# A change to a kernel

A Trainium2 kernel in Tile for eight cores. Each change is traced through the code before it is run; then its result is given, and at the end why.

## The inputs

From the reference program:

~~~python
D_MODEL = 1024
BATCH = 1
SEQ = 256
DEPTH = 2
CHUNK = 64
MIX_WIDTH = D_MODEL
RWKV_HEADS = 8
RWKV_HEAD_DIM = 64
RWKV_WIDTH = RWKV_HEADS * RWKV_HEAD_DIM
DECAY_LORA = 64
ICL_LORA = 64
GATE_LORA = 128
RWKV_IN = 3 * RWKV_WIDTH + DECAY_LORA + ICL_LORA + GATE_LORA
RET_HEADS = 4
RET_QK_DIM = 64
RET_V_DIM = 128
RET_QK_WIDTH = RET_HEADS * RET_QK_DIM
RET_V_WIDTH = RET_HEADS * RET_V_DIM
RET_IN = 2 * RET_QK_WIDTH + 2 * RET_V_WIDTH
PROJ_WIDTH = RWKV_IN + RET_IN
D_FF = 2816
ROPE_BASE = 10000.0
NORM_EPS = 1e-6
LN_X_EPS = 64e-5
kernel_name = "hybrid_rwkv7_retnet_macaron_trunk"
_drawn_inputs = setup_float32
def setup_float32(seed: int = 0) -> dict:
    key = jax.random.key(0)
    ks = jax.random.split(key, 32)
    f32 = jnp.float32
    def nrm(k, shape, scale):
        return jax.random.normal(k, shape, f32) * scale
    decay_speed = -7.0 + 5.0 * jnp.linspace(0.0, 1.0, RWKV_WIDTH, dtype=f32) ** 0.85 + 0.5
    return {
        "x": nrm(ks[0], (BATCH, SEQ, D_MODEL), 1.0),
        "ffn1_norm": 1.0 + nrm(ks[1], (DEPTH, D_MODEL), 0.1),
        "ffn1_w_gate": nrm(ks[2], (DEPTH, D_MODEL, D_FF), D_MODEL ** -0.5),
        "ffn1_w_up": nrm(ks[3], (DEPTH, D_MODEL, D_FF), D_MODEL ** -0.5),
        "ffn1_w_down": nrm(ks[4], (DEPTH, D_FF, D_MODEL), D_FF ** -0.5),
        "mix_norm": 1.0 + nrm(ks[5], (DEPTH, D_MODEL), 0.1),
        "w_in": nrm(ks[6], (DEPTH, D_MODEL, PROJ_WIDTH), D_MODEL ** -0.5),
        "shift_mu": jax.random.uniform(ks[7], (DEPTH, RWKV_IN), f32),
        "w0": decay_speed[None, :] + nrm(ks[8], (DEPTH, RWKV_WIDTH), 0.1),
        "w_lora_up": nrm(ks[9], (DEPTH, DECAY_LORA, RWKV_WIDTH), 0.1),
        "a0": nrm(ks[10], (DEPTH, RWKV_WIDTH), 0.1),
        "a_lora_up": nrm(ks[11], (DEPTH, ICL_LORA, RWKV_WIDTH), 0.5 * ICL_LORA ** -0.5),
        "g_lora_up": nrm(ks[12], (DEPTH, GATE_LORA, RWKV_WIDTH), GATE_LORA ** -0.5),
        "k_k": 0.85 + nrm(ks[13], (DEPTH, RWKV_WIDTH), 0.05),
        "k_a": 1.0 + nrm(ks[14], (DEPTH, RWKV_WIDTH), 0.05),
        "r_k": nrm(ks[15], (DEPTH, RWKV_HEADS, RWKV_HEAD_DIM), 0.1),
        "ln_x_w": 1.0 + nrm(ks[16], (DEPTH, RWKV_WIDTH), 0.1),
        "ln_x_b": nrm(ks[17], (DEPTH, RWKV_WIDTH), 0.01),
        "w_out": nrm(ks[18], (DEPTH, MIX_WIDTH, D_MODEL), MIX_WIDTH ** -0.5),
        "ffn2_norm": 1.0 + nrm(ks[19], (DEPTH, D_MODEL), 0.1),
        "ffn2_w_gate": nrm(ks[20], (DEPTH, D_MODEL, D_FF), D_MODEL ** -0.5),
        "ffn2_w_up": nrm(ks[21], (DEPTH, D_MODEL, D_FF), D_MODEL ** -0.5),
        "ffn2_w_down": nrm(ks[22], (DEPTH, D_FF, D_MODEL), D_FF ** -0.5),
        "final_norm": 1.0 + nrm(ks[23], (D_MODEL,), 0.1),
    }
def setup_float32(seed=0):
    import zlib
    import numpy as np
    out = dict(_drawn_inputs(seed))
    spreads = {}
    factors = {'k_k': 3.041, 'ln_x_b': 8.0}
    for name, (base, spread) in spreads.items():
        noise = np.random.default_rng([zlib.crc32(name.encode()), seed]).standard_normal(out[name].shape)
        drawn = base * np.exp(spread * noise) if base else spread * noise
        out[name] = __import__('jax').numpy.asarray(drawn.astype(out[name].dtype))
    for name, factor in factors.items():
        out[name] = (out[name] * factor).astype(out[name].dtype)
    return out
def setup_inputs():
    return {k: jnp.asarray(v).astype(jnp.bfloat16) for k, v in setup_float32(0).items()}
~~~

## The kernel

This version passes the check below. Parts that the changes do not touch are left out, as marked.

~~~python
import math
import numpy as np
import ml_dtypes
import concourse.bass as bass
from concourse import mybir
BF = mybir.dt.bfloat16
F32 = mybir.dt.float32
A = mybir.AluOpType
AF = mybir.ActivationFunctionType
G = [list(range(8))]
AX = ("core_a", "core_b", "hbm")
CDEC = 0.5 * math.exp(-0.5)
def input_shard_spec():
    v = (None, AX)
    return {
        "ffn1_w_gate": (None, None, AX), "ffn1_w_up": (None, None, AX), "ffn1_w_down": (None, None, AX),
        "ffn2_w_gate": (None, None, AX), "ffn2_w_up": (None, None, AX), "ffn2_w_down": (None, None, AX),
        "w_out": (None, None, AX), "mix_norm": v, "ffn2_norm": v, "final_norm": (AX,),
        "w0": v, "a0": v, "k_k": v, "k_a": v, "ln_x_w": v, "ln_x_b": v, "r_k": (None, AX, None),
        "w_lora_up": (None, None, AX), "a_lora_up": (None, None, AX), "g_lora_up": (None, None, AX),
    }
def _consts():
# ... lines 23 to 78 left out
def kernel(tc, ins, outs):
    nc = tc.nc
    with (
        tc.sbuf_pool(name="sb", bufs=1) as sb,
        tc.sbuf_pool(name="tmp", bufs=1) as tp,
        tc.psum_pool(name="ps", bufs=1) as pp,
        nc.allow_low_precision(reason="bf16 operands, fp32 accumulation"),
        tc.manual_schedule(engines={mybir.EngineType.Activation, mybir.EngineType.PE, mybir.EngineType.DVE,
                                    mybir.EngineType.Pool}),
    ):
        Kern(tc, ins, outs, sb, tp, pp).run()
class Kern:
    def __init__(self, tc, ins, outs, sb, tp, pp):
        self.tc, self.nc, self.ins, self.outs = tc, tc.nc, ins, outs
        self.sb, self.tp, self.pp = sb, tp, pp
    def ps(self, name):
        return self.pp.tile([128, 512], F32, name=name, tag="ps", bufs=4)
    def pl(self, name):
        return self.pp.tile([128, 512], F32, name=name, tag="lw", bufs=4)
    def mm(self, out, lhsT, rhs, start=True, stop=True):
        return self.nc.tensor.matmul(out, lhsT=lhsT, rhs=rhs, start=start, stop=stop, skip_group_check=True)
    def act(self, out, in_, f, **kw):
        return self.nc.scalar.activation(out, in_, f, **kw)
    def tt(self, out, a, b, op=A.mult):
        return self.nc.vector.tensor_tensor(out, a, b, op=op)
    def ts(self, out, a, s1, s2=None, op0=A.mult, op1=None):
        if op1 is None:
            return self.nc.vector.tensor_scalar(out, a, s1, None, op0=op0)
        return self.nc.vector.tensor_scalar(out, a, s1, s2, op0=op0, op1=op1)
    def stt(self, out, a, s, b, op0, op1):
        return self.nc.vector.scalar_tensor_tensor(out, a, s, b, op0=op0, op1=op1)
    def run(self):
        nc, sb, ins = self.nc, self.sb, self.ins
        sy, ac, gp = nc.sync, nc.scalar, nc.gpsimd
# ... lines 113 to 116 left out
        xin = sb.tile([128, 2, 1024], BF, name="xin", tag="io")
        for h in range(2):
            sy.dma_start(out=xin[:, h, :], in_=ins["x"][0][h * 128:(h + 1) * 128, :])
        self.cst = sb.tile([128, big.shape[1]], BF, name="cst")
        ac.dma_start(out=self.cst[:, 0:128], in_=cdram[:, 0:128])
        g1r = sb.tile([8, 128], BF, name="g1r")
# ... lines 123 to 128 left out
        xo = sb.tile([128, 2, 128], BF, name="xo")
# ... lines 130 to 135 left out
        pr_ = sb.tile([24, 64], BF, name="prows")
# ... lines 137 to 139 left out
        gr = sb.tile([7, 128], BF, name="gr")
# ... lines 141 to 150 left out
        lwr = sb.tile([128, 2, 2, 128], BF, name="lwr")
# ... lines 152 to 156 left out
        self.glu = sb.tile([128, 2, 64], BF, name="glu")
        sm.append((self.glu[:], ins["g_lora_up"][:, :, :].rearrange("l k c -> k l c")))
        self.dec = sb.tile([128, 384], BF, name="dec")
# ... lines 160 to 170 left out
        self.fing = sb.tile([128, 128], BF, name="fing")
        self.chunk(self.dec[0:1, 0:1], self.dec[:], ddram[bass.ds(pid // 2, 1), :, :].rearrange("o p c -> (o p) c"))
        self.lq = self.lq[:6] + self.lq[-1:] + self.lq[6:-1]
        self.epsn = sb.tile([128, 1], F32, name="epsn")
        gp.memset(self.epsn[:], 1e-6)
        self.epsx = sb.tile([128, 1], F32, name="epsx")
        gp.memset(self.epsx[:], 64e-5)
        self.lnh = sb.tile([128, 1], F32, name="lnh")
        gp.memset(self.lnh[:], math.log(0.5))
        self.ones = sb.tile([128, 128], F32, name="ones")
        gp.memset(self.ones[:], 1.0)
        self.oneb = sb.tile([8, 128], BF, name="oneb")
        gp.memset(self.oneb[:], 1.0)
        self.xg = [sb.tile([128, 8, 258], BF, name=f"xg{i}") for i in range(3)]
        for t in self.xg:
            gp.memset(t[:, :, 0:2], 0.0)
        self.xg = self.xg + self.xg
        self.ssq = {i: sb.tile([8, 514], BF, name=f"ssq{i}") for i in (1, 4)}
        self.sst = {i: [sb.tile([128, 8, 1], F32, name=f"sst{i}{h}") for h in range(2)] for i in (2, 3, 5)}
        self.mhalf = sb.tile([128, 1], F32, name="mhalf")
        gp.memset(self.mhalf[:], -0.5)
        self.deferred = []
        self.s1 = [sb.tile([1, 514], BF, name=f"s1{i}") for i in range(2)]
        for t in self.s1:
            gp.memset(t[:], 0.0)
        self.hb = [[sb.tile([128, 3, 128], BF, name=f"hb{j}{h}") for h in range(2)] for j in range(2)]
# ... lines 197 to 199 left out
        self.hall = [[(sb.tile([128, 8, 256], BF, name=f"hall{i}_{h}a"), sb.tile([128, 8, 128], BF, name=f"hall{i}_{h}b"))
                      for h in range(2)] for i in range(2)]
        self.hall = self.hall + self.hall
        self.mxr = [sb.tile([128, 8, 128], BF, name=f"mxr{i}") for i in range(2)]
        self.mxw = [sb.tile([128, 8, 128], BF, name=f"mxw{i}") for i in range(2)]
        self.fin = [sb.tile([128, 8, 65], F32, name=f"fin{h}") for h in range(2)]
# ... lines 206 to 213 left out
        self.xhi = sb.tile([128, 256], BF, name="xhi")
        self.xlo = sb.tile([128, 256], BF, name="xlo")
        gp.memset(self.xlo[:], 0.0)
        self.RB = sb.tile([128, 257], F32, name="RB")
        self.RQ = sb.tile([128, 256], F32, name="RQ")
        self.RT = sb.tile([128, 129], F32, name="RT")
# ... lines 220 to 244 left out
    def prep(self, gr):
        nc, sb = self.nc, self.sb
        eye = self.c("eye")
        p = self.ps("pprm")
        self.mm(p[:, 0:7], gr[:], eye[0:7, 0:7])
        self.gs = sb.tile([128, 7], F32, name="gs")
        self.ts(self.gs[:], p[:, 0:7], 1.0)
        self.mugd = self.gs[:, 5:7]
        for i in (0, 1, 4):
            self.ts(self.gs[:, i:i + 1], self.gs[:, i:i + 1], 0.5)
    def prep2(self, pr_, lwr):
        nc, sb = self.nc, self.sb
# ... lines 257 to 260 left out
        self.vec = v = sb.tile([128, 12, 2], F32, name="vec")
        self.ts(v[:], p2[:, 0:24].rearrange("p (i l) -> p i l", l=2), 1.0)
        self.vd = sb.tile([128, 6, 2], F32, name="vd")
# ... lines 264 to 268 left out
        self.lw = sb.tile([128, 2, 3, 128], BF, name="lw")
        self.brk = sb.tile([128, 2, 128], BF, name="brk")
        self.cen = sb.tile([128, 2, 2, 128], BF, name="cen2")
# ... lines 272 to 279 left out
    def c(self, k):
        a, b = self.off[k]
        return self.cst[:, a:b]
    def chunk(self, gate, out, in_):
        def go(gated):
            if gated and gate is not None:
                self.nc.gpsimd.memset(gate, 0.0)
            self.nc.sync.dma_start(out=out, in_=in_)
        self.lq.append(go)
    def ld(self, n, gated=True):
        for _ in range(min(n, len(self.lq))):
            self.lq.pop(0)(gated)
    def load_gu(self, l, w, step=4):
        t = self.sb.tile([128, 8 * 704 + 64], BF, name=f"wgu{l}{w}", tag="wgu", bufs=2)
        v = t[:, 0:5632].rearrange("p (k c) -> p k c", k=8)
        self.nc.gpsimd.memset(t[:, 5632:], 0.0)
        for k in range(0, 8, step):
            for i, n in enumerate(("gate", "up")):
                src = self.ins[f"ffn{w}_w_{n}"][l].rearrange("(k p) c -> p k c", p=128)
                o = k * 704 + i * 352
                self.chunk(t[0:1, o:o + 1], v[:, k:k + step, i * 352:(i + 1) * 352], src[:, k:k + step, :])
        return t
    def load_wd(self, l, w):
        t = self.sb.tile([128, 8, 3, 128], BF, name=f"wd{l}{w}", tag="wd", bufs=2)
        src = self.ins[f"ffn{w}_w_down"][l].rearrange("(r j) c -> r j c", r=8)
        for r in (0, 4):
            self.chunk(t[0:1, r, 0, 0:1], t[0:117, r:r + 4].rearrange("p r b c -> p r (b c)"),
                       src[r:r + 4, 0:351, :].rearrange("r (p b) c -> p r (b c)", b=3))
        self.chunk(None, t[117:118, :, 0, :], src[:, 351:352, :].rearrange("r o c -> o r c"))
        return t
    def load_win(self, l):
        pid = self.pid
        t = self.sb.tile([128, 8, 768], BF, name=f"win{l}", tag="win", bufs=2)
        src = self.ins["w_in"][l].rearrange("(k p) c -> p k c", p=128)
        hd = pid // 2
        def dm(o, n, s):
            self.chunk(t[0:1, 0, o:o + 1], t[:, :, o:o + n], src[:, :, s])
# ... lines 317 to 325 left out
    def load_wo(self, l):
        w = self.sb.tile([128, 8, 128], BF, name=f"wow{l}", tag="wow", bufs=2)
        r = self.sb.tile([128, 8, 128], BF, name=f"wor{l}", tag="wor", bufs=2)
        src = self.ins["w_out"][l]
        for h in range(2):
            pr = slice(h * 64, h * 64 + 64)
            self.chunk(w[h * 64:h * 64 + 1, 0, 0:1], w[pr], src[0:512, :].rearrange("(r q) d -> q r d", q=64))
            self.chunk(r[h * 64:h * 64 + 1, 0, 0:1], r[pr], src[512:1024, :].rearrange("(r q) d -> q r d", q=64))
        return w, r
    def bcast(self, dst, src, pat):
        cc = self.cc
        sem = cc.sems[self.nsem]
        self.nsem += 1
        inc = cc.remote_dma_broadcast_einops(dst, src, remote_sem=sem, repeat=pat)
        cc.wait_inc(sem, inc, acquire=[dst])
    def startup(self, xin, xo, g1r):
        nc, sb = self.nc, self.sb
        ident = self.c("eye")
        g1f = sb.tile([128, 8], F32, name="g1f")
        wm = sb.tile([128, 256], BF, name="warm")
# ... lines 346 to 353 left out
        junk = sb.tile([128, 1024], BF, name="junk")
        ssqt = sb.tile([128, 2], F32, name="ssqt")
        xg = self.xg[0]
        for h in range(2):
            for j in range(2):
                p = self.pp.tile([128, 512], BF, name="pst", tag="ps", bufs=4)
# ... lines 360 to 373 left out
        for h in range(2):
            m = sb.tile([128, 1], F32, name=f"mean0{h}")
# ... lines 376 to 378 left out
    def own_x(self):
        p = self.pp.tile([128, 256], BF, name="pst", tag="ps", bufs=4)
        for h in range(2):
            self.nc.tensor.transpose(p[:, h * 128:(h + 1) * 128], self.xo[:, h, :], self.c("eye"))
        self.ts(self.xhi[:], p[:], 1.0)
    def norm_R(self, h, m):
        r = self.tp.tile([128, 1], F32, name=f"rst{h}")
        self.nc.gpsimd.tensor_tensor(r[:], m, self.mhalf[:], op=A.pow)
        d = self.tp.tile([128, 128], F32, name=f"dgr{h}")
        self.ts(d[:], self.c("eye"), r[:])
        p = self.ps("psR")
        self.mm(p[:, 0:128], self.ones[:, :], d[:])
        self.act(self.RB[:, 1 + h * 128:129 + h * 128], p[:, 0:128], AF.Copy)
    def sum_m(self, xi, h):
        m = self.tp.tile([128, 1], F32, name=f"msum{h}")
        self.nc.vector.reduce_sum(m[:], self.sst[xi][h][:], axis=mybir.AxisListType.XY)
        return m[:]
    def send_x(self, hs, ps, s, gi, xo):
# ... lines 397 to 399 left out
        for h, p in zip(hs, ps):
            xs = tp.tile([128, 128], BF, name=f"xs{h}")
            self.ts(xs[:], p, self.gs[:, gi:gi + 1])
            self.bcast(self.xg[xo][:, :, 2 + h * 128:130 + h * 128], xs[:], "R p c -> S p R c")
        for h, p in zip(hs, ps):
            sq = tp.tile([128, 128], BF, name=f"sq{h}")
            self.act(sq[:], p, AF.Square, scale=s)
            sqs.append(sq)
        def rest():
            for h, p, sq in zip(hs, ps, sqs):
                q = self.ps("psq")
                if to_ffn:
                    self.mm(q[:, 0:1], sq[:], self.c("onec"))
                    sm = tp.tile([128, 1], F32, name=f"smt{h}")
# ... lines 414 to 428 left out
    def run_deferred(self):
        d, self.deferred = self.deferred, []
        for fn in d:
            fn()
    def ffn(self, fi, wgu, wd, xi, xo, gi, first=False, last=False, prep=None, loads=0):
        nc, tp = self.nc, self.tp
        xg = self.xg[xi]
        MB = (118, 117, 117)
        w = lambda k, b, t: wgu[:, k * 704 + t * 352 + b:k * 704 + t * 352 + b + 382:3]
        def gu(p, b, h, t, k):
            self.mm(p[:, 0:128], w(k, b, t), xg[:, k, 2 + h * 128:130 + h * 128], start=(k == 0), stop=(k == 7))
        R = lambda M, h: self.RB[:M, 1 + h * 128:129 + h * 128]
        def ev1(p, b, h):
            M = MB[b]
            t1 = tp.tile([128, 128], BF, name="t1", bufs=3)
            self.tt(t1[:M], p[:M, 0:128], R(M, h))
            sl = tp.tile([128, 128], BF, name="sil", bufs=3)
            self.act(sl[:M], t1[:M], AF.Silu)
            return sl
        def ev2(p, sl, b, h):
            M = MB[b]
            rs = tp.tile([128, 128], F32, name="rs", bufs=2)
            self.tt(rs[:M], sl[:M], R(M, h))
            hb = self.hb[fi % 2][h]
            self.tt(hb[:M, b, :], p[:M, 0:128], rs[:M])
            if b == 1:
                self.bcast(self.hall[fi][h][0][:118], hb[:118, 0:2, :].rearrange("p b c -> p (b c)"), "R p c -> S p R c")
            elif b == 2:
                self.bcast(self.hall[fi][h][1][:117], hb[:117, 2, :], "R p c -> S p R c")
        PG, PU = [None] * 3, [None] * 3
# ... lines 459 to 485 left out
        GB, UB, SB = [None] * 3, [None] * 3, [None] * 3
        def gB(b):
            GB[b] = self.ps(f"pg{b}")
            for k in range(8):
                gu(GB[b], b, 1, 0, k)
        def uB(b):
            UB[b] = self.pl(f"pu{b}")
            for k in range(8):
                gu(UB[b], b, 1, 1, k)
# ... lines 495 to 515 left out
        for h in range(2):
            pd = self.ps(f"pd{h}")
            sl = slice(h * 128, h * 128 + 128)
            if first and h == 1:
                self.warm(20, pd)
            if not first:
                self.mm(pd[:, 0:128], self.c("eye2"), self.xhi[:, sl], start=True, stop=False)
                self.mm(pd[:, 0:128], self.c("eye2"), self.xlo[:, sl], start=False, stop=False)
            for b in range(3):
                M = MB[b]
# ... lines 526 to 533 left out
            if h == 0:
                pend = rest
            else:
                self.deferred.append(rest)
    def hsl(self, fi, h, b, M, r):
        a, c = self.hall[fi][h]
        return c[:M, r, :] if b == 2 else a[:M, r, b * 128:b * 128 + 128]
    def final(self, fi, wd):
        nc, tp, sb = self.nc, self.tp, self.sb
        for h in range(2):
            pd = self.pl(f"pd{h}")
            payf = sb.tile([128, 65], F32, name=f"pay{h}")
            pay = payf[:].bitcast(BF)
            sl = slice(h * 128, h * 128 + 128)
            self.mm(pd[:, 0:128], self.xhi[:, sl], self.c("eye2"), start=True, stop=False)
            self.mm(pd[:, 0:128], self.xlo[:, sl], self.c("eye2"), start=False, stop=False)
            for b in range(3):
                M = 118 if b == 0 else 117
                for r in range(8):
                    self.mm(pd[:, 0:128], self.hsl(fi, h, b, M, r), wd[:M, r, b, :], start=False,
                            stop=(b == 2 and r == 7))
            self.tt(pay[:, 0:128], pd[:, 0:128], self.fing[:])
            jk = tp.tile([128, 128], BF, name="jk")
            self.act(jk[:], pd[:, 0:128], AF.Square, scale=0.5, accum_out=payf[:, 64:65])
            self.bcast(self.fin[h][:], payf[:], "R p c -> S p R c")
        o = sb.tile([128, 2, 8, 128], BF, name="o", tag="io")
        for h in range(2):
            fv = self.fin[h][:].bitcast(BF)
            st = sb.tile([128, 1], F32, name=f"st{h}")
            nc.vector.reduce_sum(st[:], self.fin[h][:, :, 64:65], axis=mybir.AxisListType.XY)
            l2 = sb.tile([128, 1], F32, name=f"l2{h}")
            self.act(l2[:], st[:], AF.Ln, scale=1.0 / 1024, bias=self.epsn[:])
            rr = sb.tile([128, 1], F32, name=f"rr{h}")
            self.act(rr[:], l2[:], AF.Exp, scale=-0.5, bias=self.lnh[:])
            self.ts(o[:, h, 0:5, :], fv[:, 0:5, 0:128], rr[:])
            self.act(o[:, h, 5:8, :], fv[:, 5:8, 0:128], AF.Copy, scale=rr[:])
            nc.sync.dma_start(out=self.outs[0][0][h * 128:(h + 1) * 128, :],
                              in_=o[:, h].rearrange("p r c -> p (r c)"))
    def fill(self, n):
        while self.fq and n > 0:
            c, fn = self.fq.pop(0)
            fn()
            n -= c
    def warm(self, n, p=None):
        p = p if p is not None else self.wb
        for _ in range(n):
            self.mm(p[:, 384:512], self.wm[:, 0:128], self.wm[:, 0:128], start=False, stop=True)
    def mixer(self, l, win, wo, xi, xo, gi):
        nc, tp = self.nc, self.tp
        gp = nc.gpsimd
        xg = self.xg[xi]
        V = lambda i: self.vec[:, i, l:l + 1]
        VD = lambda i: self.vd[:, i, l:l + 1]
        wow, wor = wo
        f = lambda n, sh, dt=BF: tp.tile(sh, dt, name=n)
        HP = [slice(0, 64), slice(64, 128)]
        v2 = lambda t: t[:].rearrange("p (c t) -> p c t", c=2)
        eye64, lev, mg = self.c("eye64"), self.c("lev"), self.c("maskg")
        def proj(p, col, ks):
            for k in ks:
                for h in range(2):
                    self.mm(p[HP[h], 0:129], win[:, k, col:col + 64], xg[:, k, 1 + 128 * h:130 + 128 * h],
                            start=(k == 0), stop=(k == 7))
        def mulR(name, p):
            a = f("sa_" + name, [128, 129])
            self.tt(a[:], p[:, 0:129], self.RT[:])
            return a
        def shift(name, a, mu, eng=None):
            d = f("sd_" + name, [128, 128])
            (eng or nc.vector).tensor_tensor(d[:], a[:, 0:128], a[:, 1:129], op=A.subtract)
            s = f("ss_" + name, [128, 128])
            self.stt(s[:], d[:], mu, a[:, 1:129], A.mult, A.add)
            return s
        gau = f("gau", [128, 257])
        qku = f("qku", [128, 256])
        rv = f("rv", [128, 256])
        pgd = self.ps("pgdA")
        for k in range(8):
            self.mm(pgd[:, 0:129], win[:, k, 128:256], xg[:, k, 1:130], start=(k == 0), stop=(k == 7))
        self.run_deferred()
        self.ld(18 if l == 0 else 4)
        self.act(gau[:, 0:129], pgd[:, 0:129], AF.Copy)
        def retA():
            pqk = self.ps("pqkA")
            for k in range(8):
                self.mm(pqk[:, 0:128], win[:, k, 448:576], xg[:, k, 2:130], start=(k == 0), stop=(k == 7))
            prv = self.ps("prvA")
            for k in range(8):
                self.mm(prv[:, 0:128], xg[:, k, 2:130], win[:, k, 576:704], start=(k == 0), stop=(k == 7))
            self.act(qku[:, 0:128], pqk[:, 0:128], AF.Copy)
            self.act(rv[:, 0:128], prv[:, 0:128], AF.Copy)
        if l == 1:
            retA()
        if self.p2:
            self.p2()
        p_wd = self.pl("p_wd")
        proj(p_wd, 0, range(0, 3))
        pR = self.ps("psR")
# ... lines 632 to 637 left out
        lnt = f("lnt", [128, 129], F32)
        self.act(lnt[:], pR[:, 0:129], AF.Ln, scale=1.0 / 1024, bias=self.epsn[:])
        self.act(self.RT[:], lnt[:], AF.Exp, scale=-0.5)
        nc.scalar.preload_act_table_set("exp_and_others")
        p_k = self.pl("p_k")
        proj(p_k, 320, range(8))
        a_wd = mulR("wd", p_wd)
        s_wd = shift("wd", a_wd, V(7))
        tw = f("tw", [128, 128])
        self.act(tw[:], s_wd[:], AF.Tanh)
        for pq_ in HP:
            gp.tensor_copy(self.RB[pq_, 0:129], self.RT[0:64, :])
            gp.tensor_copy(self.RB[pq_, 129:257], self.RT[64:128, 1:129])
        p_ad = self.pl("p_ad")
        proj(p_ad, 64, range(8))
        p_r = self.pl("p_r")
        proj(p_r, 256, range(8))
        pz = self.ps("pz")
        self.mm(pz[:, 0:128], self.lw[:, l, 0, :], tw[:])
        self.wb = None
        self.ret_fill(l, win, xg, gau, qku, rv, V, mulR, proj)
        T = self.T
        self.fill(8)
        a_k = mulR("k", p_k)
        d_k = f("sd_k", [128, 128])
        self.tt(d_k[:], a_k[:, 0:128], a_k[:, 1:129], A.subtract)
        a_ad = mulR("ad", p_ad)
        s_k = f("ss_k", [128, 128])
        self.stt(s_k[:], d_k[:], V(9), a_k[:, 1:129], A.mult, A.add)
        th = f("th", [128, 128], F32)
        self.act(th[:], pz[:, 0:128], AF.Tanh, scale=0.5, bias=VD(0))
        kk = f("kk", [128, 128])
        self.ts(kk[:], s_k[:], V(2))
        ei = f("ei", [128, 2, 65])
        ksq = f("ksq", [128, 129])
        gp.memset(ei[:, :, 0:1], 1.0)
        gp.memset(ksq[:, 0:1], 0.0)
        gp.tensor_tensor(ksq[:, 1:129], kk[:], kk[:], op=A.mult)
        gp.tensor_copy(self.RQ[0:64, :], self.RB[0:64, 1:257])
        gp.tensor_tensor(self.RQ[64:128, :], self.RB[64:128, 1:257], self.RB[64:128, 1:257], op=A.mult)
        if l == 0:
            self.ld(4)
        cs = f("cs", [128, 128], F32)
        for c in range(2):
            sl = slice(c * 64, c * 64 + 64)
            nc.vector.tensor_tensor_scan(cs[:, sl], th[:, sl], self.ones[:, 0:64], 0.0, op0=A.add, op1=A.add)
        a_r = mulR("r", p_r)
        d_r = f("sd_r", [128, 128])
        gp.tensor_tensor(d_r[:], a_r[:, 0:128], a_r[:, 1:129], op=A.subtract)
        pa = self.ps("pa")
        self.mm(pa[:, 0:128], self.lw[:, l, 1, :], a_ad[:, 1:129], start=True, stop=False)
        self.mm(pa[:, 0:128], self.lw[:, l, 2, :], a_ad[:, 0:128], start=False, stop=True)
        self.fill(16 if l == 0 else 8)
        pq = self.ps("pq")
        self.mm(pq[:, 0:2], ksq[:, 1:129], self.c("bmc"))
        self.mm(pq[:, 2:4], ksq[:, 0:128], self.c("bmc"))
        en = f("en", [128, 2, 64])
        dcy = f("dcy", [128, 2], F32)
        csv = cs[:].rearrange("p (c t) -> p c t", c=2)
        ta = f("ta", [128, 128])
        self.act(ta[:], pa[:, 0:128], AF.Tanh, scale=0.5, bias=VD(1))
        self.act(ei[:, :, 1:65], csv, AF.Exp, scale=-CDEC)
        self.act(en[:], csv, AF.Exp, scale=CDEC)
        km = f("km", [128, 128])
        self.act(km[:], ta[:], AF.Identity, scale=VD(2), bias=VD(3))
        self.act(dcy[:], csv[:, :, 63], AF.Exp, scale=-CDEC)
        KR = f("KR", [128, 2, 2, 64])
        BK = f("BK", [128, 2, 2, 64])
        b2 = f("b2", [128, 128])
        lam = f("lam", [128, 4], F32)
        self.ts(lam[:], pq[:, 0:4], -2e-24, op0=A.min)
        nc.vector.reciprocal(lam[:], lam[:])
        self.stt(b2[:], ta[:], 1.0, kk[:], A.add, A.mult)
        self.tt(KR[:, 0], v2(kk), ei[:, :, 0:64])
        self.tt(BK[:, 0], v2(b2), en[:])
        self.fill(8)
        if l == 0:
            self.fill(8)
        PG = [self.ps(f"pgram{h}") for h in range(2)]
        CP = HP
        for h in range(2):
            for c in range(2):
                self.mm(PG[h][CP[c], 0:64], BK[HP[h], 0, c, :], KR[HP[h], 0, c, :])
                self.mm(PG[h][CP[c], 256:320], KR[HP[h], 0, c, :], BK[HP[h], 0, c, :])
        fl = lambda t, i: t[:, i].rearrange("p c t -> p (c t)")
        ptm = self.ps("ptm")
        self.mm(ptm[:, 0:128], fl(BK, 0), self.c("eye"))
        self.mm(ptm[:, 256:384], fl(KR, 0), self.c("eye"))
        ZW = [[None] * 6 for _ in range(2)]
        for h in range(2):
            zw = f(f"ZW{h}0", [128, 128])
            self.stt(zw[:, 0:64], PG[h][:, 256:320], lam[:, 2 + h:3 + h], lev[:, 0:64], A.mult, A.mult)
            self.stt(zw[:, 64:128], PG[h][:, 0:64], lam[:, h:h + 1], mg[:, 0:64], A.mult, A.mult)
            ZW[h][0] = zw
        Zc = lambda h, i, c: ZW[h][i][CP[c], 0:64]
        Wc = lambda h, i, c: ZW[h][i][CP[c], 64:128]
        PTW = [self.pl(f"ptw{h}") for h in range(2)]
        def initT(h):
            for c in range(2):
                self.mm(PTW[h][CP[c], 0:64], Wc(h, 0, c), eye64[CP[c]], start=True, stop=False)
                self.mm(PTW[h][CP[c], 64:128], eye64[CP[c]], Wc(h, 0, c), start=False, stop=False)
        def hopT(i, h):
            n = 128 if i < 4 else 64
            for c in range(2):
                self.mm(PTW[h][CP[c], 0:64], Wc(h, i, c), Zc(h, i, c), start=False, stop=True)
            if i < 4:
                for c in range(2):
                    self.mm(PTW[h][CP[c], 64:128], Zc(h, i, c), Wc(h, i, c), start=False, stop=True)
            zw = f(f"ZW{h}{i + 1}", [128, 128])
            self.tt(zw[:, 0:n], PTW[h][:, 0:n], lev[:, 64 + i * 128:64 + i * 128 + n])
            ZW[h][i + 1] = zw
        PY = [None, None]
        Y = [f(f"Y{h}", [128, 128]) for h in range(2)]
        def hopY(i, h):
            for c in range(2):
                self.mm(PY[h][CP[c], 0:128], Zc(h, i, c), Y[h][CP[c], :], start=False, stop=True)
            Yn = f(f"Y{h}", [128, 128])
            self.act(Yn[:], PY[h][:, 0:128], AF.Copy)
            Y[h] = Yn
        for h in range(2):
            self.act(Y[h][:, 0:64], ptm[:, h * 64:h * 64 + 64], AF.Copy, scale=lam[:, h:h + 1])
        s_r = f("ss_r", [128, 128])
        self.stt(s_r[:], d_r[:], V(10), a_r[:, 1:129], A.mult, A.add)
        self.tt(KR[:, 1], v2(s_r), ei[:, :, 1:65])
        self.fill(4)
        for h in range(2):
            initT(h)
            hopT(0, h)
        self.fill(3)
        for h in range(2):
            for c in range(2):
                self.mm(PG[h][CP[c], 64:128], BK[HP[h], 0, c, :], KR[HP[h], 1, c, :])
        for h in range(2):
            self.stt(Y[h][:, 64:128], PG[h][:, 64:128], lam[:, h:h + 1], mg[:, 64:128], A.mult, A.mult)
        kh = f("kh", [128, 128])
        self.tt(kh[:], s_k[:], km[:])
        T["kh"], T["s_r"] = kh, s_r
        if l == 0:
            self.ld(3)
        else:
            self.ld(5)
        for h in range(2):
            hopT(1, h)
        self.tt(BK[:, 1], v2(kh), en[:])
        def hopY0(h):
            PY[h] = self.pl(f"pY{h}")
            for c in range(2):
                self.mm(PY[h][CP[c], 0:128], eye64[CP[c]], Y[h][CP[c], :], start=True, stop=False)
            hopY(0, h)
# ... lines 787 to 790 left out
        for h in range(2):
            for c in range(2):
                self.mm(PG[h][CP[c], 128:256], BK[HP[h], 1, c, :], KR[HP[h], :, c, :])
        self.mm(ptm[:, 128:256], fl(BK, 1), self.c("eye"))
        GK = [f(f"GK{h}", [128, 128]) for h in range(2)]
        for h in range(2):
            self.tt(GK[h][:], PG[h][:, 128:256], mg[:, 128:256])
        tm = f("tm", [128, 3, 128])
        self.act(tm[:, 0:2], ptm[:, 128:384].rearrange("p (i c) -> p i c", i=2), AF.Copy)
        for h in range(2):
            hopY(1, h)
        self.fill(8 if l == 0 else 4)
        for h in range(2):
            hopT(3, h)
        for h in range(2):
            hopY(2, h)
        self.fill(5)
        for h in range(2):
            hopT(4, h)
        for h in range(2):
            hopY(3, h)
        a_v = T["a_v"]
        ptv = self.ps("ptv")
        self.mm(ptv[:, 0:128], a_v[:, 1:129], self.cen[:, l, 0, :], start=True, stop=False)
        self.mm(ptv[:, 0:128], a_v[:, 0:128], self.cen[:, l, 1, :], start=False, stop=True)
        self.ts(tm[:, 2], ptv[:, 0:128], 1.0)
        self.fill(4)
        for h in range(2):
            hopY(4, h)
        ktok = lambda c, h: tm[CP[c], 0, HP[h]]
        Ktok = lambda c, h: tm[CP[c], 1, HP[h]]
        Vtok = lambda c, h: tm[CP[c], 2, HP[h]]
        pav = self.ps("pav")
        for h in range(2):
            for c in range(2):
                self.mm(pav[CP[c], h * 64:h * 64 + 64], GK[h][CP[c], 0:64], Vtok(c, h))
        av = f("av", [128, 2, 64])
        self.ts(av[:], pav[:, 0:128].rearrange("p (h c) -> p h c", h=2), 1.0)
        AV = lambda c, h: av[CP[c], h, :]
        self.fill(3)
        for h in range(2):
            hopY(5, h)
        self.fill(2)
        Q = lambda c, h: Y[h][CP[c], 0:64]
        E = lambda c, h: Y[h][CP[c], 64:128]
        OY = [None, None]
        def initOY(c):
            p = self.pl(f"pOY{c}")
            for h in range(2):
                o = HP[h]
                fin = (c == 0 and h == 0)
                self.mm(p[o, 0:64], AV(c, h), E(c, h), start=True, stop=False)
                self.mm(p[o, 0:64], Vtok(c, h), GK[h][CP[c], 64:128], start=False, stop=fin)
            OY[c] = p
        initOY(1)
        hn = [0, 1, 1]
        p01 = self.pl("pS01")
        p2 = self.pl("pS2")
        PS = [p01, p01, p2]
        for ch in (1, 2, 0):
            h, c = ch // 2, ch % 2
            o = HP[hn[ch]]
            self.mm(PS[ch][o, 0:64], Q(c, h), AV(c, h), start=True, stop=False)
            self.mm(PS[ch][o, 0:64], ktok(c, h), Vtok(c, h), start=False, stop=(ch == 0))
        MF = [None, None]
        for c in (1, 0):
            pm = self.ps(f"pmf{c}")
            for h in range(2):
                self.mm(pm[HP[h], 0:128], Ktok(c, h), Y[h][CP[c], :])
            MF[c] = pm
        initOY(0)
        pe1 = f("pe1", [128, 1], F32)
        gp.tensor_copy(pe1[64:128, :], dcy[0:64, 1:2])
        Ms, Fs = [None, None], [None, None]
        decs = [dcy[0:64, 0:1], pe1[64:128, :], dcy[64:128, 0:1]]
        S = [f(f"S{ch}", [128, 64]) for ch in range(3)]
        def stS(ch):
            o = HP[hn[ch]]
            self.ts(S[ch][o, :], PS[ch][o, 0:64], decs[ch])
        def stM(ch):
            o = HP[hn[ch]]
            nx = ch + 1
            self.mm(PS[nx][HP[hn[nx]], 0:64], Ms[nx % 2][o, :], S[ch][o, :], start=False, stop=True)
        def stO(ch):
            o = HP[hn[ch]]
            self.mm(OY[(ch + 1) % 2][o, 0:64], S[ch][o, :], Fs[(ch + 1) % 2][o, :], start=False, stop=True)
        def addM(c):
            Ms[c] = f(f"Ms{c}", [128, 64])
            self.tt(Ms[c][:], MF[c][:, 0:64], eye64, A.add)
        def addF(c):
            Fs[c] = f(f"Fs{c}", [128, 64])
            self.tt(Fs[c][:], MF[c][:, 64:128], KR[:, 1, c, :], A.add)
        stS(0)
        addM(1)
        stM(0)
        addM(0)
        addF(1)
        stO(0)
        stS(1)
        stM(1)
        addF(0)
        stO(1)
        stS(2)
        self.warm(6, T["po"])
        stO(2)
        self.warm(4, T["po"])
        self.fill(100)
        pms, u0, g1, g2 = self.rout
        nc.scalar.preload_act_table_set("natural_log_exp_and_others")
        ysq = f("ysq", [128, 128])
        ug = f("ug", [128, 128], F32)
        lm = f("lm", [128, 128], F32)
        pv = self.ps("pv")
        for c in range(2):
            sl = slice(c * 64, c * 64 + 64)
            self.act(ysq[:, sl], OY[c][:, 0:64], AF.Square)
        self.mm(pv[:, 0:128], self.c("b64"), ysq[:])
        self.act(lm[:], pms[:, 0:128], AF.Ln, bias=self.epsn[:])
        lv = f("lv", [128, 128], F32)
        self.act(lv[:], pv[:, 0:128], AF.Ln, bias=self.epsx[:])
        rm = f("rm", [128, 128], F32)
        self.act(rm[:], lm[:], AF.Exp, scale=-0.5, bias=self.lnh[:])
        rl = f("rl", [128, 128], F32)
        self.act(rl[:], lv[:], AF.Exp, scale=-0.5)
        for c in range(2):
            sl = slice(c * 64, c * 64 + 64)
            self.tt(ug[:, sl], OY[c][:, 0:64], g1[:, sl])
        mr = f("mr", [128, 128])
        self.tt(mr[:], u0[:], rm[:])
        self.bcast(self.mxr[l][:], mr[:], "R p c -> S p R c")
        un = f("un", [128, 128], F32)
        self.tt(un[:], ug[:], rl[:])
        mw = f("mw", [128, 128])
        self.tt(mw[:], un[:], g2[:], A.add)
        self.bcast(self.mxw[l][:], mw[:], "R p c -> S p R c")
        pw = self.ps("pwarm")
        for _ in range(30):
            self.mm(pw[:, 0:128], self.wm[:, 0:128], self.wm[:, 0:128])
        pds = [self.pl("pd0"), self.pl("pd1")]
        for h in range(2):
            sl = slice(h * 128, h * 128 + 128)
            self.mm(pds[h][:, 0:128], self.c("eye"), self.xhi[:, sl], start=True, stop=False)
            self.mm(pds[h][:, 0:128], self.c("eye"), self.xlo[:, sl], start=False, stop=False)
# ... lines 934 to 940 left out
    def ret_fill(self, l, win, xg, gau, qku, rv, V, mulR, proj):
        nc, tp, gp = self.nc, self.tp, self.nc.gpsimd
        f = lambda n, sh, dt=BF: tp.tile(sh, dt, name=n)
        self.T = T = {}
        q = self.fq
        P = lambda fn: q.append((1, fn))
        add = lambda fn: q.append((0, fn))
        def new(k, t):
            T[k] = t
            return t
        def mmk(key, sl, lw, rhs, mids={}):
            def one(k):
                if k == 0:
                    new(key, self.ps(key))
                self.wb = T[key]
                self.mm(T[key][sl], lw(k), rhs(k), start=(k == 0), stop=(k == 7))
            for k in range(8):
                if k in mids:
                    mids[k]()
                P(lambda k=k: one(k))
        hh = (slice(0, 128), slice(0, 128))
        if l == 0:
            mmk("pqkA", hh, lambda k: win[:, k, 448:576], lambda k: xg[:, k, 2:130])
            mmk("prvA", hh, lambda k: xg[:, k, 2:130], lambda k: win[:, k, 576:704],
                {4: lambda: add(lambda: self.act(qku[:, 0:128], T["pqkA"][:, 0:128], AF.Copy))})
        mmk("pqkB", hh, lambda k: win[:, k, 448:576], lambda k: xg[:, k, 130:258],
            {4: lambda: add(lambda: self.act(rv[:, 0:128], T["prvA"][:, 0:128], AF.Copy))} if l == 0 else {})
        def m1():
            add(lambda: self.act(qku[:, 128:256], T["pqkB"][:, 0:128], AF.Copy))
            add(lambda: gp.tensor_tensor(new("qk", f("qk", [128, 256]))[:], qku[:], self.RQ[:], op=A.mult))
            add(lambda: gp.tensor_tensor(new("r1", f("r1", [128, 256]))[:], T["qk"][:], self.c("cos"), op=A.mult))
        mmk("pgdB", hh, lambda k: win[:, k, 128:256], lambda k: xg[:, k, 130:258], {4: m1})
        def m2():
            add(lambda: self.act(gau[:, 129:257], T["pgdB"][:, 0:128], AF.Copy))
            add(lambda: gp.tensor_tensor(new("ga", f("ga", [128, 257]))[:], gau[:], self.RB[:, 0:257], op=A.mult))
            add(lambda: gp.tensor_tensor(new("gd_", f("gd_", [128, 256]))[:], T["ga"][:, 0:256], T["ga"][:, 1:257], op=A.subtract))
        mmk("prvB", hh, lambda k: xg[:, k, 130:258], lambda k: win[:, k, 576:704], {4: m2})
        def vone(k):
            if k == 0:
                new("p_v", self.ps("p_v"))
            self.wb = T["p_v"]
            proj(T["p_v"], 384, [k])
        for k in range(8):
            if k == 2:
                add(lambda: self.act(rv[:, 128:256], T["prvB"][:, 0:128], AF.Copy))
            P(lambda k=k: vone(k))
        P(lambda: self.mm(new("prt", self.ps("prt"))[:, 0:256], self.c("perm"), T["qk"][:]))
        add(lambda: new("a_v", mulR("v", T["p_v"])))
        add(lambda: self.stt(new("gsf", f("gsf", [128, 256]))[:], T["gd_"][:], self.mugd[:, l:l + 1], T["ga"][:, 1:257], A.mult, A.add))
        add(lambda: gp.tensor_tensor(new("rkp", f("rkp", [128, 128]))[:], T["s_r"][:], T["kh"][:], op=A.mult))
        def m3():
            add(lambda: self.act(new("tg", f("tg", [128, 256]))[:], T["gsf"][:], AF.Tanh, scale=0.5))
            add(lambda: self.tt(new("r2", f("r2", [128, 256]))[:], T["prt"][:, 0:256], self.c("sin")))
            add(lambda: gp.tensor_tensor(new("sdv", f("sdv", [128, 128]))[:], T["a_v"][:, 0:128], T["a_v"][:, 1:129], op=A.subtract))
        def m4():
            add(lambda: self.tt(new("qr", f("qr", [64, 256]))[:], T["r1"][0:64, :], T["r2"][0:64, :], A.add))
            add(lambda: self.tt(new("kr", f("kr", [64, 256]))[:], T["r1"][64:128, :], T["r2"][64:128, :], A.add))
        mmk("prg", (slice(0, 64), slice(0, 256)), lambda k: win[:, k, 704:768], lambda k: xg[:, k, 2:258], {1: m3, 4: m4})
        def sc1():
            p = new("psc", self.ps("psc"))
            self.mm(p[:, 0:256], T["kr"][:, 0:128], T["qr"][:])
        P(sc1)
        P(lambda: self.mm(T["psc"][:, 256:384], T["kr"][:, 128:256], T["qr"][:, 128:256]))
        add(lambda: self.act(new("rgu", f("rgu", [64, 256]))[:], T["prg"][0:64, 0:256], AF.Copy))
        add(lambda: gp.tensor_tensor(new("rgp", f("rgp", [64, 256]))[:], T["rgu"][:], self.RB[0:64, 1:257], op=A.mult))
        add(lambda: self.ts(new("sg", f("sg", [128, 256]))[:], T["tg"][:], 0.5, 0.5, op0=A.mult, op1=A.add))
        P(lambda: self.mm(new("pb", self.ps("pb"))[:, 0:128], self.brk[:, l, :], T["rkp"][:]))
        add(lambda: self.tt(new("sc", f("sc", [128, 384]))[:], T["psc"][:, 0:384], self.dec[:]))
        def gate():
            p = new("pgg", self.ps("pgg"))
            for h in range(2):
                self.mm(p[h * 64:h * 64 + 64, 0:128], self.glu[:, l, :], T["sg"][:, h * 128:h * 128 + 128])
        P(gate)
        add(lambda: self.stt(new("sv", f("sv", [128, 128]))[:], T["sdv"][:], V(11), T["a_v"][:, 1:129], A.mult, A.add))
        add(lambda: self.act(new("gg", f("gg", [128, 128]))[:], T["pgg"][:, 0:128], AF.Copy))
        add(lambda: self.tt(new("bv", f("bv", [128, 128]))[:], T["pb"][:, 0:128], T["sv"][:]))
        def outp():
            p = new("po", self.ps("po"))
            self.mm(p[:, 0:256], rv[:, 0:128], T["sc"][:, 0:256], start=True, stop=False)
            self.mm(p[:, 128:256], rv[:, 128:256], T["sc"][:, 256:384], start=False, stop=True)
        P(outp)
        add(lambda: self.act(new("rgt", f("rgt", [64, 256]))[:], T["rgp"][:], AF.Tanh, scale=0.5))
        add(lambda: self.act(new("osq", f("osq", [128, 256]))[:], T["po"][:, 0:256], AF.Square))
        add(lambda: self.act(new("g1", f("g1", [128, 128]))[:], T["gg"][:], AF.Copy, scale=V(5)))
        add(lambda: self.stt(new("sgl", f("sgl", [64, 256]))[:], T["rgt"][:], 1.0, T["rgp"][:], A.add, A.mult))
        def ms():
            p = new("pms", self.ps("pms"))
            for h in range(2):
                self.mm(p[h * 64:h * 64 + 64, 0:128], self.c("m128"), T["osq"][:, h * 128:h * 128 + 128])
        P(ms)
        def gated():
            u0 = new("u0", f("u0", [128, 128]))
            for h in range(2):
                sl = slice(h * 128, h * 128 + 128)
                self.tt(u0[h * 64:h * 64 + 64, :], T["po"][0:64, sl], T["sgl"][:, sl])
        add(gated)
        add(lambda: self.stt(new("g2", f("g2", [128, 128]))[:], T["bv"][:], V(6), T["gg"][:], A.add, A.mult))
        def done():
            self.rout = (T["pms"], T["u0"], T["g1"], T["g2"])
        add(done)
~~~

## The check

Each version is built for the chip and then run in the instruction-level simulator with its race detector on. The run must end, and the outputs must be finite and agree with the reference within bounds. A version can fail by a data race, a semaphore race, a deadlock, NaN or inf, wrong values, a read of memory that it has not written, or a refusal by the build. The simulator fills memory that was never written with NaN and refuses most reads of bytes that still belong to an earlier tile. Tile gives a tile its slot at its first write; tiles of one tag take their slots in the order in which the code first writes them, while other ready work may be reordered; a deadlock over slots is found when the kernel is built. The race detector takes semaphore waits and drains, with what follows from them, as order. Queue order serves between TensorE's matmuls and transposes, except in the row-tile case below; on another engine it does not order a compute instruction's write after an earlier compute instruction's read, whatever the distance. It also counts as data races, when nothing orders them, two engines on one PSUM bank and 32-partition quadrant, reads included; two matmuls from different row tiles of one tiling mode into one bank and quadrant; and two Pool instructions in which different Q7 cores both read or both write the same 16 partitions, the cores being counted from each operand's start partition. A wait on an engine's compute instruction covers its earlier compute instructions. Most reads of SBUF or PSUM bytes last written under another tensor's name are refused, padding included.

## Change 1, to the kernel above

~~~diff
--- before.py
+++ after.py
@@ -687,10 +687,6 @@
         pa = self.ps("pa")
         self.mm(pa[:, 0:128], self.lw[:, l, 1, :], a_ad[:, 1:129], start=True, stop=False)
         self.mm(pa[:, 0:128], self.lw[:, l, 2, :], a_ad[:, 0:128], start=False, stop=True)
-        self.fill(16 if l == 0 else 8)
-        pq = self.ps("pq")
-        self.mm(pq[:, 0:2], ksq[:, 1:129], self.c("bmc"))
-        self.mm(pq[:, 2:4], ksq[:, 0:128], self.c("bmc"))
         en = f("en", [128, 2, 64])
         dcy = f("dcy", [128, 2], F32)
         csv = cs[:].rearrange("p (c t) -> p c t", c=2)
@@ -698,18 +694,22 @@
         self.act(ta[:], pa[:, 0:128], AF.Tanh, scale=0.5, bias=VD(1))
         self.act(ei[:, :, 1:65], csv, AF.Exp, scale=-CDEC)
         self.act(en[:], csv, AF.Exp, scale=CDEC)
+        self.fill(16 if l == 0 else 8)
+        pq = self.ps("pq")
+        self.mm(pq[:, 0:2], ksq[:, 1:129], self.c("bmc"))
+        self.mm(pq[:, 2:4], ksq[:, 0:128], self.c("bmc"))
         km = f("km", [128, 128])
         self.act(km[:], ta[:], AF.Identity, scale=VD(2), bias=VD(3))
         self.act(dcy[:], csv[:, :, 63], AF.Exp, scale=-CDEC)
         KR = f("KR", [128, 2, 2, 64])
         BK = f("BK", [128, 2, 2, 64])
         b2 = f("b2", [128, 128])
+        self.stt(b2[:], ta[:], 1.0, kk[:], A.add, A.mult)
+        self.tt(KR[:, 0], v2(kk), ei[:, :, 0:64])
+        self.tt(BK[:, 0], v2(b2), en[:])
         lam = f("lam", [128, 4], F32)
         self.ts(lam[:], pq[:, 0:4], -2e-24, op0=A.min)
         nc.vector.reciprocal(lam[:], lam[:])
-        self.stt(b2[:], ta[:], 1.0, kk[:], A.add, A.mult)
-        self.tt(KR[:, 0], v2(kk), ei[:, :, 0:64])
-        self.tt(BK[:, 0], v2(b2), en[:])
         self.fill(8)
         if l == 0:
             self.fill(8)
@@ -756,14 +756,14 @@
             Y[h] = Yn
         for h in range(2):
             self.act(Y[h][:, 0:64], ptm[:, h * 64:h * 64 + 64], AF.Copy, scale=lam[:, h:h + 1])
+        self.fill(12)
         s_r = f("ss_r", [128, 128])
         self.stt(s_r[:], d_r[:], V(10), a_r[:, 1:129], A.mult, A.add)
         self.tt(KR[:, 1], v2(s_r), ei[:, :, 1:65])
-        self.fill(4)
         for h in range(2):
             initT(h)
             hopT(0, h)
-        self.fill(3)
+        self.fill(5)
         for h in range(2):
             for c in range(2):
                 self.mm(PG[h][CP[c], 64:128], BK[HP[h], 0, c, :], KR[HP[h], 1, c, :])
@@ -799,12 +799,12 @@
         self.act(tm[:, 0:2], ptm[:, 128:384].rearrange("p (i c) -> p i c", i=2), AF.Copy)
         for h in range(2):
             hopY(1, h)
-        self.fill(8 if l == 0 else 4)
+        self.fill(2)
         for h in range(2):
             hopT(3, h)
         for h in range(2):
             hopY(2, h)
-        self.fill(5)
+        self.fill(1)
         for h in range(2):
             hopT(4, h)
         for h in range(2):
@@ -814,7 +814,7 @@
         self.mm(ptv[:, 0:128], a_v[:, 1:129], self.cen[:, l, 0, :], start=True, stop=False)
         self.mm(ptv[:, 0:128], a_v[:, 0:128], self.cen[:, l, 1, :], start=False, stop=True)
         self.ts(tm[:, 2], ptv[:, 0:128], 1.0)
-        self.fill(4)
+        self.fill(1)
         for h in range(2):
             hopY(4, h)
         ktok = lambda c, h: tm[CP[c], 0, HP[h]]
@@ -827,10 +827,10 @@
         av = f("av", [128, 2, 64])
         self.ts(av[:], pav[:, 0:128].rearrange("p (h c) -> p h c", h=2), 1.0)
         AV = lambda c, h: av[CP[c], h, :]
-        self.fill(3)
+        self.fill(1)
         for h in range(2):
             hopY(5, h)
-        self.fill(2)
+        self.fill(1)
         Q = lambda c, h: Y[h][CP[c], 0:64]
         E = lambda c, h: Y[h][CP[c], 64:128]
         OY = [None, None]
@@ -859,6 +859,7 @@
                 self.mm(pm[HP[h], 0:128], Ktok(c, h), Y[h][CP[c], :])
             MF[c] = pm
         initOY(0)
+        self.warm(3, OY[1])
         pe1 = f("pe1", [128, 1], F32)
         gp.tensor_copy(pe1[64:128, :], dcy[0:64, 1:2])
         Ms, Fs = [None, None], [None, None]
@@ -886,14 +887,14 @@
         addM(0)
         addF(1)
         stO(0)
+        self.warm(2, OY[1])
         stS(1)
         stM(1)
         addF(0)
         stO(1)
         stS(2)
-        self.warm(6, T["po"])
+        self.warm(2, OY[1])
         stO(2)
-        self.warm(4, T["po"])
         self.fill(100)
         pms, u0, g1, g2 = self.rout
         nc.scalar.preload_act_table_set("natural_log_exp_and_others")
@@ -975,34 +976,36 @@
             add(lambda: gp.tensor_tensor(new("ga", f("ga", [128, 257]))[:], gau[:], self.RB[:, 0:257], op=A.mult))
             add(lambda: gp.tensor_tensor(new("gd_", f("gd_", [128, 256]))[:], T["ga"][:, 0:256], T["ga"][:, 1:257], op=A.subtract))
         mmk("prvB", hh, lambda k: xg[:, k, 130:258], lambda k: win[:, k, 576:704], {4: m2})
+        add(lambda: self.act(rv[:, 128:256], T["prvB"][:, 0:128], AF.Copy))
         def vone(k):
             if k == 0:
-                new("p_v", self.ps("p_v"))
-            self.wb = T["p_v"]
+                new("p_v", self.pl("p_v"))
             proj(T["p_v"], 384, [k])
         for k in range(8):
-            if k == 2:
-                add(lambda: self.act(rv[:, 128:256], T["prvB"][:, 0:128], AF.Copy))
             P(lambda k=k: vone(k))
+        def rgone(k):
+            if k == 0:
+                new("prg", self.pl("prg"))
+            self.mm(T["prg"][0:64, 0:256], win[:, k, 704:768], xg[:, k, 2:258], start=(k == 0), stop=(k == 7))
+        for k in range(8):
+            P(lambda k=k: rgone(k))
+            if k == 4:
+                add(lambda: new("a_v", mulR("v", T["p_v"])))
+        add(lambda: self.act(new("rgu", f("rgu", [64, 256]))[:], T["prg"][0:64, 0:256], AF.Copy))
         P(lambda: self.mm(new("prt", self.ps("prt"))[:, 0:256], self.c("perm"), T["qk"][:]))
-        add(lambda: new("a_v", mulR("v", T["p_v"])))
+        add(lambda: gp.tensor_tensor(new("sdv", f("sdv", [128, 128]))[:], T["a_v"][:, 0:128], T["a_v"][:, 1:129], op=A.subtract))
+        add(lambda: self.tt(new("r2", f("r2", [128, 256]))[:], T["prt"][:, 0:256], self.c("sin")))
+        add(lambda: gp.tensor_tensor(new("rgp", f("rgp", [64, 256]))[:], T["rgu"][:], self.RB[0:64, 1:257], op=A.mult))
+        add(lambda: gp.tensor_tensor(new("rkp", f("rkp", [128, 128]))[:], T["s_r"][:], T["kh"][:], op=A.mult))
+        add(lambda: self.tt(new("qr", f("qr", [64, 256]))[:], T["r1"][0:64, :], T["r2"][0:64, :], A.add))
+        add(lambda: self.tt(new("kr", f("kr", [64, 256]))[:], T["r1"][64:128, :], T["r2"][64:128, :], A.add))
         add(lambda: self.stt(new("gsf", f("gsf", [128, 256]))[:], T["gd_"][:], self.mugd[:, l:l + 1], T["ga"][:, 1:257], A.mult, A.add))
-        add(lambda: gp.tensor_tensor(new("rkp", f("rkp", [128, 128]))[:], T["s_r"][:], T["kh"][:], op=A.mult))
-        def m3():
-            add(lambda: self.act(new("tg", f("tg", [128, 256]))[:], T["gsf"][:], AF.Tanh, scale=0.5))
-            add(lambda: self.tt(new("r2", f("r2", [128, 256]))[:], T["prt"][:, 0:256], self.c("sin")))
-            add(lambda: gp.tensor_tensor(new("sdv", f("sdv", [128, 128]))[:], T["a_v"][:, 0:128], T["a_v"][:, 1:129], op=A.subtract))
-        def m4():
-            add(lambda: self.tt(new("qr", f("qr", [64, 256]))[:], T["r1"][0:64, :], T["r2"][0:64, :], A.add))
-            add(lambda: self.tt(new("kr", f("kr", [64, 256]))[:], T["r1"][64:128, :], T["r2"][64:128, :], A.add))
-        mmk("prg", (slice(0, 64), slice(0, 256)), lambda k: win[:, k, 704:768], lambda k: xg[:, k, 2:258], {1: m3, 4: m4})
+        add(lambda: self.act(new("tg", f("tg", [128, 256]))[:], T["gsf"][:], AF.Tanh, scale=0.5))
         def sc1():
             p = new("psc", self.ps("psc"))
             self.mm(p[:, 0:256], T["kr"][:, 0:128], T["qr"][:])
         P(sc1)
         P(lambda: self.mm(T["psc"][:, 256:384], T["kr"][:, 128:256], T["qr"][:, 128:256]))
-        add(lambda: self.act(new("rgu", f("rgu", [64, 256]))[:], T["prg"][0:64, 0:256], AF.Copy))
-        add(lambda: gp.tensor_tensor(new("rgp", f("rgp", [64, 256]))[:], T["rgu"][:], self.RB[0:64, 1:257], op=A.mult))
         add(lambda: self.ts(new("sg", f("sg", [128, 256]))[:], T["tg"][:], 0.5, 0.5, op0=A.mult, op1=A.add))
         P(lambda: self.mm(new("pb", self.ps("pb"))[:, 0:128], self.brk[:, l, :], T["rkp"][:]))
         add(lambda: self.tt(new("sc", f("sc", [128, 384]))[:], T["psc"][:, 0:384], self.dec[:]))
~~~

### Trace

1. The hunks in order.
 - pq hunk: the fill of 16 or 8 and the `pq` matmuls move behind the ACT writes of `ta`, `ei`, `en`. On DVE, `lam` moves behind `b2`, `KR[:,0]`, `BK[:,0]`.
 - Fill hunks: `fill(12)` is added before `s_r`, 4 dropped, 3 becomes 5. Later counts become 2, 1, 1, 1, 1.
 - Warm hunks: `warm` writes columns 384:512 of `OY[1]` instead of `T["po"]`, at three places.
 - Queue hunk: `p_v` and `prg` go from tag "ps" to "lw" (4 slots each). `prg` comes before `prt`, and the adds are reordered.

2. Does each queue entry find its T keys? Costed entries for l=0: pqkA 1-8, prvA 9-16, pqkB 17-24, pgdB 25-32, prvB 33-40, p_v 41-48, prg 49-56, prt 57, psc 58-59, pb 60, gate 61, outp 62, ms 63. Printed fills reach 8, 24, 32, 40, 52, 57, then 59, 60, 61, 62, 63. For l=1 the first 16 are absent: 8, 16, 24, 36, 41, and 41 is prt again.
 `rkp` needs `T["s_r"]` and `T["kh"]`. `fill(5)` stops right after prt, because n reaches 0 before the zero-cost adds. `T["kh"], T["s_r"] = kh, s_r` follows, and `rkp` is popped at the start of `fill(2)`. Closed by that line. Lines 787-790 are left out; a fill there would also come after it.

3. Is `a_v = T["a_v"]` set before `ptv`? Its add follows prg k=4, entry 53 (37 for l=1), inside `fill(5)`. All eight p_v entries were issued in `fill(12)`. `sdv` comes after it, `rgu` after prg k=7, and `rgp` after `rgu`. `r2` follows prt; `qr` and `kr` follow `r1` (added by m1) and `r2`; `gsf` uses `ga` and `gd_` from m2; `tg` follows `gsf`; `sg` follows `tg`. Every producer precedes its consumer.

4. Can tag "lw" deadlock? First writes: p_wd, p_k, p_ad, p_r, p_v, prg, ptw0, ptw1, pY0, pY1, pOY1, pS01, pS2, pOY0, pd0, pd1. The `PTW` tile() calls precede `fill(12)`, but the slot comes at `initT`, after p_v and prg.
 - p_v follows p_wd (read by `a_wd`), prg follows p_k (`a_k`), ptw0 follows p_ad (`a_ad`), ptw1 follows p_r (`a_r`). All four reads are issued before `fill(12)`.
 - pY0 needs p_v: `a_v` was issued in `fill(5)`, and the printed `hopY0` definition comes later. pY1 needs prg: the `rgu` copy is in `fill(5)`, before prt.
 - pOY1 and pS01 need ptw0 and ptw1, read last in `hopT(4)`. pS2 and pOY0 need pY0 and pY1, read in `hopY(5)`.
 - pd0 and pd1 can take the slots of pS01 and pS2, whose last readers `stS(1)` and `stS(2)` precede them.
 No release depends on a later PE instruction.

5. Can tag "ps" deadlock, since `rv[:,128:256]` is now popped only in `fill(12)`? For l=0: psR, pz, pqkA, pa, prvA, pqkB, pq, pgdB, prvB, PG0, PG1, ptm, prt, psc, pb, ptv, pgg, pav, po, pms, pmf1, pmf0, pv, pwarm.
 - pq reuses pa, read by `ta`, now issued earlier. pgdB reuses pqkA; the qku copy sits between prvA k3 and k4, before pgdB. prvB can reuse prvA, read between pqkB k3 and k4.
 - PG0 reuses pqkB (m1), PG1 reuses pq (`lam`), ptm reuses pgdB (m2). prt reuses prvB, whose copy starts `fill(12)`, behind the `Y` copies on ACT; those need only ptm and `lam`.
 - psc and pb reuse PG0 and PG1, read by `GK`. ptv reuses ptm (`tm`); pgg reuses prt (`r2`); pav reuses ptv, read by the write of `tm[:, 2]`.
 - po can reuse psc: `sc` is popped before outp. pms, pmf1 and pmf0 can then take the slots of pb (`bv`), pgg (`gg`) and pav (`av`), and pv and pwarm those of pmf1 and pmf0 (`addF`).
 For l=1 the tail is the same, and PG0, PG1 and ptm take the slots of pqkB, pgdB and pq; all read earlier. No cycle.

6. Does moving `lam` break a reader? `zw` and the scaled `Y` copies come after `nc.vector.reciprocal(lam[:], lam[:])`. `pq` is written before `lam` reads it. `b2`, `KR` and `BK` do not use `lam`.

7. Does `warm` on `OY[1]` corrupt the sums? `initOY(1)` starts a group on partitions 0-63 and one on 64-127. The Trainium skill's PSUM page says a starting matmul clears the written bits of the whole bank on the quadrants it writes, so columns 384:512 are clear in all four. `warm` uses `start=False`: the first overwrites, later ones add, nothing clears columns 0:64. Readers take `OY[c][:, 0:64]` only. The first `warm` follows `initOY(0)`, so `OY[1]` exists. Stale bytes are not summed.

8. Can `warm` race across row tiles? It uses all 128 rows; initOY and stO use 64 rows, so they are not row tiles of one mode. initOY(1) uses rows 64-127 and stO(0) rows 0-63 into quadrants 0-1; stO(0) needs S[0], which DVE made from `PS[0]` matmuls issued after initOY(1), so that wait covers it. stO(2) uses rows 64-127 into partitions 64-127, as initOY(1) does. DVE and ACT read `OY[1]` only after stO(2). For reused banks, psc contracts 64 rows in PG0's old bank; its slot waits on the DVE `GK` read of the last PG matmul.

9. Pool order becomes sdv, rgp, rkp, then pe1. The three start all operands at partition 0, so cores match partitions. rgp reads `RB[0:64]`, the half the shifted RQ multiply (`RB[64:128]`) does not read. pe1 touches only `dcy` and its own bytes. No new shared bytes between different cores appear.

10. `self.wb` is no longer set by p_v and prg, so it stays at prvB. Every printed `warm` call after this point passes a tile, so it is not used there; lines 934-940 are left out. The DVE adds `qr` and `kr` keep both inputs in one quadrant. Matmul shapes are unchanged, and each lw tile is still one bank.

11. No fault is found. The riskiest access is the move of p_v and prg into "lw" ahead of ptw and pY; it closes with `add(lambda: new("a_v", mulR("v", T["p_v"])))` and the `rgu` copy, both popped in `fill(5)` before pY0 and pY1. The narrow count for `rkp` closes in both layers. The forecast is a pass, with remaining doubt in the left-out lines.

Verdict before the run: it passes the check (chance of passing: 86 in 100).

### Result

The version passed the check.

## Why change 1 passed

A near version deadlocked:

~~~text
concourse.bass_interp.DeadlockException: Deadlock detected!
Tile pY1_979 (needed by I-980, InstMatmult from kernel.py::99) is waiting for a slot of tag 'lw' of pool 'ps' (bufs=4); all of that tag's slots are held by pY0_972, prg_909, ptw0_885, ptw1_886.
Tile wd12_1845 (needed by I-2164, InstDMACopy from kernel.py::287) is waiting for a slot of tag 'wd' of pool 'sb' (bufs=2); all of that tag's slots are held by wd02_571, wd11_574.
If the tiles on a line above must be live at the same time, raise bufs= for their tag or give some of them another tag.
[cut]
~~~

From that version to this one:

~~~diff
--- before.py
+++ after.py
@@ -992,6 +992,6 @@
             if k == 4:
                 add(lambda: new("a_v", mulR("v", T["p_v"])))
+        add(lambda: self.act(new("rgu", f("rgu", [64, 256]))[:], T["prg"][0:64, 0:256], AF.Copy))
         P(lambda: self.mm(new("prt", self.ps("prt"))[:, 0:256], self.c("perm"), T["qk"][:]))
-        add(lambda: self.act(new("rgu", f("rgu", [64, 256]))[:], T["prg"][0:64, 0:256], AF.Copy))
         add(lambda: gp.tensor_tensor(new("sdv", f("sdv", [128, 128]))[:], T["a_v"][:, 0:128], T["a_v"][:, 1:129], op=A.subtract))
         add(lambda: self.tt(new("r2", f("r2", [128, 256]))[:], T["prt"][:, 0:256], self.c("sin")))
~~~

With `prg` moved to tag `lw`, the pass depended most on the `rgu` copy being queued before `prt`. In layer 0 the fills reach entry 52 after `fill(12)` and 57 after `fill(5)`. Entries 49-56 are `prg` and 57 is `prt`. In layer 1 they reach 36 and 41, with `prg` at 33-40 and `prt` at 41. `fill` stops once `n` is 0, even if zero-cost adds remain. The `rgu` copy, queued before `prt`, is therefore issued in `fill(5)`. It is the reader that lets `prg`'s slot go before `pY1` is first written.

The near version queues that copy just after `prt`. Among the printed fills it then comes out only in `fill(2)`, behind the `hopY` copies on ACT. Those for `h` = 1 read `pY1`, and `pY1` needs `prg`'s slot. `tc.manual_schedule` lists Activation, and the deadlock shows that the `rgu` copy was not moved ahead of them. The message shows this: `pY1_979` waits on `lw`, held by `pY0_972`, `prg_909`, `ptw0_885` and `ptw1_886`. `pY0` had taken `p_v`'s slot. The `wd12_1845` line is likely downstream of the same stall.

The rule comes from the code and the message: a slot frees only after its tile's last access, here its last reader, and here that reader must not stand behind an instruction that needs the slot. The deadlock is found while building, so the near version gives no program.

The trace in hindsight. Step 4 decided it: `pY1` takes `prg`'s slot, and "the `rgu` copy is in `fill(5)`, before prt". The near run shows what happens when that copy is one entry later. Recounting gives the same fill totals, 57 and 41, the same order of first writes in `lw` and `ps` in both layers, and the same row and partition ranges in step 8. Steps 2, 4 and 10 met left-out lines: the `hopY0` calls are not printed, and 787-790 and 934-940 stayed open. The pass settles that nothing there breaks the check in the simulator; the chip is not run.

To carry over. When a tile moves to another tag and its reader sits in a budgeted filler queue, count whether that reader, including zero-cost entries after the last costed one, is issued before the tile that reuses its slot and before work on the same engine that needs that tile.
